# A change to a kernel

A Trainium2 kernel in raw Bass. Each change is traced through the code before it is run; then its result is given, and at the end why.

## The inputs

From the reference program:

~~~python
D_MODEL = 1024
BATCH = 1
SEQ = 512
DEPTH = 2
CHUNK = 64
N_A_LAYERS = DEPTH // 2
N_B_LAYERS = DEPTH - N_A_LAYERS
POOL_WINDOWS = (2, 4, 8, 16)
N_POOL_GROUPS = len(POOL_WINDOWS)
POOL_GROUP_DIM = D_MODEL // N_POOL_GROUPS
HEAD_DIM = 64
N_HEADS = D_MODEL // HEAD_DIM
N_KV_HEADS = N_HEADS // 8
GROUP = N_HEADS // N_KV_HEADS
WINDOW = 128
WINDOW_CHUNKS = WINDOW // CHUNK
ROPE_THETA = 10000.0
N_EXPERTS = 32
TOP_K = 4
D_FF = D_MODEL // 4
EXPERT_BLOCK = 512
SWIGLU_LIMIT = 7.0
SWIGLU_ALPHA = 1.702
LN_EPS = 1e-5
DEEPNORM_ALPHA = (2.0 * DEPTH) ** 0.25
DEEPNORM_BETA = (8.0 * DEPTH) ** -0.25
kernel_name = "yoco_pool_swa_sink_moe_deepnorm_trunk"
_drawn_inputs = setup_inputs
def setup_inputs(seed: int = 0) -> dict:
    key = jax.random.key(seed)
    ks = jax.random.split(key, 24)
    f32 = jnp.float32
    D = D_MODEL
    sd = D ** -0.5
    nrm = lambda k, shape, s: jax.random.normal(k, shape, f32) * s
    kv_dim = N_KV_HEADS * HEAD_DIM
    w_k = nrm(ks[10], (D, kv_dim), sd)
    w_v = nrm(ks[11], (D, kv_dim), sd * DEEPNORM_BETA)
    return {
        "x": nrm(ks[0], (BATCH, SEQ, D), 1.0),
        "c": nrm(ks[1], (BATCH, D), 1.0),
        "w_ada": nrm(ks[2], (DEPTH, D, 6 * D), sd),
        "b_ada": nrm(ks[3], (DEPTH, 6 * D), 0.01),
        "ln_g": 1.0 + nrm(ks[4], (DEPTH, 2, D), 0.05),
        "ln_b": nrm(ks[5], (DEPTH, 2, D), 0.01),
        "pool_w": nrm(ks[6], (N_A_LAYERS, N_POOL_GROUPS, POOL_GROUP_DIM, POOL_GROUP_DIM),
                       POOL_GROUP_DIM ** -0.5 * DEEPNORM_BETA),
        "pool_scale": 1.0 + nrm(ks[7], (N_A_LAYERS, D), 0.1),
        "w_kv_ada": nrm(ks[8], (D, 2 * D), sd),
        "b_kv_ada": nrm(ks[9], (2 * D,), 0.01),
        "w_kv": jnp.concatenate([w_k, w_v], axis=1),
        "w_q": nrm(ks[12], (N_B_LAYERS, D, N_HEADS * HEAD_DIM), sd),
        "w_o": nrm(ks[13], (N_B_LAYERS, N_HEADS * HEAD_DIM, D),
                    (N_HEADS * HEAD_DIM) ** -0.5 * DEEPNORM_BETA),
        "sinks": nrm(ks[14], (N_B_LAYERS, N_HEADS), 0.5),
        "w_router": nrm(ks[15], (DEPTH, D, N_EXPERTS), sd),
        "b_router": nrm(ks[16], (DEPTH, N_EXPERTS), 0.01),
        "w_up": nrm(ks[17], (DEPTH, N_EXPERTS, D, 2 * D_FF), sd),
        "b_up": nrm(ks[18], (DEPTH, N_EXPERTS, 2 * D_FF), 0.01),
        "w_down": nrm(ks[19], (DEPTH, N_EXPERTS, D_FF, D), D_FF ** -0.5 * DEEPNORM_BETA),
        "b_down": nrm(ks[20], (DEPTH, N_EXPERTS, D), 0.01),
    }
def setup_inputs(seed=0):
    import zlib
    import numpy as np
    out = dict(_drawn_inputs(seed))
    spreads = {}
    factors = {'b_ada': 2.686,
     'b_kv_ada': 33.487,
     'sinks': 8.0,
     'b_router': 2.999,
     'b_up': 8.0,
     'b_down': 7.217}
    for name, (base, spread) in spreads.items():
        noise = np.random.default_rng([zlib.crc32(name.encode()), seed]).standard_normal(out[name].shape)
        drawn = base * np.exp(spread * noise) if base else spread * noise
        out[name] = __import__('jax').numpy.asarray(drawn.astype(out[name].dtype))
    for name, factor in factors.items():
        out[name] = (out[name] * factor).astype(out[name].dtype)
    return out
~~~

## The kernel

This version passes the check below. Parts that the changes do not touch are left out, as marked.

~~~python
from contextlib import ExitStack
import concourse.bass as bass
import numpy as np
from concourse import mybir
F32 = mybir.dt.float32
BF16 = mybir.dt.bfloat16
I32 = mybir.dt.int32
U32 = mybir.dt.uint32
ALU = mybir.AluOpType
ACT = mybir.ActivationFunctionType
AX = mybir.AxisListType.X
P = 128
D = 1024
SEQ = 512
TILES = SEQ // P
KC = D // P
NE = 32
TOP = 4
FF = 256
KF = FF // P
UP = 2 * FF
# ... lines 22 to 26 left out
NCHUNK = SEQ // CHUNK
WINDOWS = (2, 4, 8, 16)
PG = D // len(WINDOWS)
# ... lines 30 to 35 left out
HALF = 512
RING = 4
SLOT = KC * UP + KF * D
VEC = 6
C_IDENT = 0
C_SLOT = C_IDENT + P
C_COS = C_SLOT + SEQ
C_SIN = C_COS + TILES * HD // 2
C_EXP = C_SIN + TILES * HD // 2
C_PART = C_EXP + NE
# ... lines 46 to 53 stand in the diff
    c[:, C_IDENT:C_IDENT + P] = np.eye(P)
    c[:, C_SLOT:C_SLOT + SEQ] = np.arange(SEQ)
    pos = np.arange(SEQ, dtype=np.float32)
    inv = (np.float32(10000.0) ** (-np.arange(0, HD, 2, dtype=np.float32) / HD)).astype(np.float32)
    ang = (pos[:, None] * inv[None, :]).astype(np.float32)
    for at, f in ((C_COS, np.cos), (C_SIN, np.sin)):
        c[:, at:at + TILES * HD // 2] = f(ang).reshape(TILES, P, HD // 2).transpose(1, 0, 2).reshape(P, -1)
    c[:, C_EXP:C_EXP + NE] = np.arange(NE)
    c[:, C_PART] = p
    for i in range(TILES):
        c[:, C_VAL + 4 * i] = TOP * p
        c[:, C_VAL + 4 * i + 1] = TOP * P * i
        c[:, C_VAL + 4 * i + 3] = -NO_ROW
    c[:, C_SEL:C_SEL + NE] = (p[:, None] % NE) == np.arange(NE)
    before = (p[:, None] <= p[None, :]).astype(np.float32)
    pool = np.zeros((P, len(WINDOWS), 2, REACH), np.float32)
    t = np.arange(REACH)
    for g, w in enumerate(WINDOWS):
        inside = (t[None, :] >= p[:, None]) & (t[None, :] < p[:, None] + w)
        for first in (0, 1):
            count = np.minimum(t + 1, w) if first else np.full(REACH, w)
            pool[:, g, first] = np.where(inside, 1.0 / count.astype(np.float32), 0.0) - (t[None, :] == p[:, None])
# ... lines 76 to 104 left out
def build(nc, x, c, w_ada, b_ada, ln_g, ln_b, pool_w, pool_scale, w_kv_ada, b_kv_ada, w_kv,
# ... lines 106 to 120 left out
    with ctx:
        def sb(name, shape, dt=F32):
            return ctx.enter_context(nc.sbuf_tensor(name, shape, dt))
        def sem(name):
            return ctx.enter_context(nc.semaphore(name))
        h_dram = [nc.dram_tensor(f"h_rows{l}", [SEQ, D], F32, kind="Internal").ap() for l in range(2)]
        y_dram = [nc.dram_tensor(f"y_rows{l}", [NO_ROW, D], F32, kind="Internal").ap() for l in range(2)]
        ring = sb("ring", [P, RING * SLOT])
        xres = sb("xres", [P, TILES, D])
        big1 = sb("big1", [P, TILES * D])
        big2 = sb("big2", [P, TILES * D])
        vec = sb("vec", [P, VEC, D])
        lnp = sb("lnp", [P, 2, D])
        work = sb("work", [P, 4, D])
        spare = sb("spare", [P, 1536])
        cst = sb("cst", [P, C_ALL])
        bf_tri = sb("bf_tri", [P, P], BF16)
        bf_ones = sb("bf_ones", [P, P], BF16)
        bf_sel = sb("bf_sel", [3 * NE, NE], BF16)
        bup3 = sb("bup3", [3 * NE, UP], BF16)
        rank = sb("rank", [P, TILES, NE])
        vals = sb("vals", [P, TILES, NE, 4], BF16)
        wr = sb("wr", [P, KC, NE])
        c_col = sb("c_col", [P, KC])
        c_sig = sb("c_sig", [P, KC])
        br = sb("br", [P, 2, NE])
        sink = sb("sink", [P, 8])
        stat = sb("stat", [P, 2, 2, 6])
        mv = sb("mv", [P, 2, 8])
        tiny = sb("tiny", [P, 64])
        top8 = sb("top8", [P, TILES, 8])
        gate = sb("gate", [P, TILES, TOP])
        gsum = sb("gsum", [P, 3 * TILES])
        blk_col = sb("blk_col", [P, 2])
# ... lines 155 to 163 stand in the diff
        k_t = big2[:, 0:KVH * SEQ].rearrange("p (h t) -> p h t", h=KVH)
        v_at = big2[:, 1024:1536].rearrange("p (i d) -> p i d", i=TILES)
        v_off = big2[:, 1536:2048].rearrange("p (i d) -> p i d", i=TILES)
        q_rope = big2[:, 2048:3072]
        o_t = big2[:, 3072:4096].rearrange("p (a t) -> p a t", a=NH // 2)
# ... lines 169 to 177 stand in the diff
        sig = work[:, 3, 768:1024]
        prob = lnp[:, 0, :].rearrange("p (g k) -> p g k", g=8)
        prob_t = lnp[:, 1, :]
        bd = spare[0:NE, 0:D]
        gate_t = spare[0:NE, D:D + SEQ]
        bup_f = spare[0:3 * NE, 0:UP]
        rope_a = spare[:, 0:512]
        rope_b = spare[:, 512:1024]
        k_dup = big2[:, 2048:3072].rearrange("p (i h d) -> p i h d", i=TILES, h=KVH)
# ... lines 187 to 198 left out
        ps = [ctx.enter_context(nc.psum_tensor(f"ps{i}", [P, 2, HALF], F32)) for i in range(4)]
        ident = cst[:, C_IDENT:C_IDENT + P]
        names = """const_landed c_landed before_landed x_landed misc_landed wr_landed vecs_landed lnp_landed
            bup_landed bdown_landed pscale_landed sigmoid_ready c_act_ready consts_cast ada_mm ada_ready
            hpool_ready pool_mm pool_t_ready poolmix_mm gate_scaled var_ready std_ready scale_ready zn_ready
            x_ready h_ready h_stored turn_mm h_t_ready logits_mm dve_chain mask_ready rank_mm blkcol_ready
# ... lines 205 to 218 stand in the diff
            return ring[:, r * SLOT:r * SLOT + cols]
        def wait_slot(eng, key):
            n = plan[key]
            eng.wait_ge(slot_landed[n % RING], 16 * uses(n))
# ... lines 223 to 229 left out
        for h in range(2):
            used_up[("w_q", 0, h)] = (s["q_mm"], TILES)
            used_up[("w_o", 0, h)] = (s["wo_mm"], TILES)
# ... lines 233 to 236 left out
        def _(sp):
            def wait_free(n):
# ... lines 239 to 241 left out
                if prior[0] == "expert":
                    end = sp.value_load(table[0:1, T_END + prior[2]:T_END + prior[2] + 1],
                                        min_val=1, max_val=48)
                    sp.wait_ge(m[prior[1]]["down_done"], end)
# ... lines 246 to 273 left out
            def load_vectors(keys):
                for key in keys:
                    src = b_kv_ada[:, key[1] * D:(key[1] + 1) * D] if key[0] == "kv" else \
                        b_ada[key[0]:key[0] + 1, key[1] * D:(key[1] + 1) * D]
                    sp.dma_start(vec[:, vslot[key], :], src.to_broadcast([P, D])).then_inc(s["vecs_landed"], 16)
            def load_norm(q):
                l, j = divmod(q, 2)
                sp.dma_start(lnp[:, 0, :], ln_g[l, j:j + 1].to_broadcast([P, D])).then_inc(s["lnp_landed"], 16)
                sp.dma_start(lnp[:, 1, :], ln_b[l, j:j + 1].to_broadcast([P, D])).then_inc(s["lnp_landed"], 16)
# ... lines 283 to 288 left out
            def store_h(l):
                for i in range(TILES):
# ... lines 291 to 294 left out
                    sp.dma_start(h_dram[l][i * P:(i + 1) * P, :], h_tile[v % 2]).then_inc(s["h_stored"], 16)
            def expert_loads(l, following):
# ... lines 297 to 299 left out
                def pass_on(r, turn):
                    sp.wait_ge(slot_landed[r], turn * 16 + (base[r] + 16))
                    sp.sem_inc(m[l]["up_weights_landed"], 1)
                    sp.wait_ge(down_landed[r], turn * 16 + (base_down[r] + 16))
                    sp.sem_inc(m[l]["weights_landed"], 1)
                pass_on(0, 0)
                sp.wait_ge(s["table_ready"], l + 1)
                with sp.Fori(0, NE // RING - 1) as turn:
                    for r in range(RING):
                        pass_on((r + 1) % RING, turn + (r + 1) // RING)
                        e = turn * RING + r
                        end = sp.value_load(table[0:1, bass.ds(e + T_END, 1)], min_val=1, max_val=48)
                        sp.wait_ge(m[l]["down_done"], end)
# ... lines 313 to 316 left out
                    if following:
                        load_static(following[r])
            def collect(l):
                for i in range(TILES):
# ... lines 321 to 328 stand in the diff
            items = sorted(plan, key=plan.get)
            first = [k for k in items if plan[k] < expert_start[0]]
            mid = [k for k in items if plan[k] > expert_start[0]]
            sp.dma_start(c_col[:, :], c.rearrange("b (p k) -> p (b k)", k=KC)).then_inc(s["c_landed"], 16)
            for k in first[:2]:
# ... lines 334 to 337 left out
            for k in first[2:4]:
                load_static(k)
            sp.dma_start(work[:, 0, 0:P], before).then_inc(s["before_landed"], 16)
            sp.dma_start(work[:, 1, :], pool_scale.to_broadcast([P, D])).then_inc(s["pscale_landed"], 16)
# ... lines 342 to 347 left out
            for k in first[4:]:
# ... lines 349 to 377 left out
            sp.wait_ge(s["z_ready"], 2 * TILES)
# ... lines 379 to 384 left out
            for i in range(TILES):
                sp.wait_ge(s["x_ready"], 3 * TILES + i + 1)
                sp.dma_start(out[0, i * P:(i + 1) * P, :], xres[:, i, :]).then_inc(s["out_stored"], 16)
            sp.wait_ge(s["out_stored"], 16 * TILES)
        @block.gpsimd
        def _(pool):
# ... lines 391 to 463 stand in the diff
        @block.tensor
        def _(pe):
            def ada(key):
                g = ada_at[key]
                skey = ("kv_ada", 0, key[1]) if key[0] == "kv" else ("ada", key[0], key[1])
                w = slot_view(plan[skey], KC * HALF)
# ... lines 470 to 472 left out
                for k in range(KC):
                    mm = pe.matmul(ps[3][:, g % 2, :], c_sig[:, k:k + 1].to_broadcast([P, P]),
                                   w[:, k * HALF:(k + 1) * HALF], start=(k == 0), stop=(k == KC - 1))
                    if k == KC - 1:
                        mm.then_inc(s["ada_mm"], 1)
            def turn(v):
# ... lines 479 to 481 left out
                for k in range(KC):
                    mm = pe.transpose(ps[v % 2][:, k // 4, (k % 4) * P:(k % 4 + 1) * P],
                                      h_tile[v % 2][:, k:D:KC], ident)
# ... lines 485 to 499 left out
            def ranks(l):
# ... lines 501 to 511 left out
                for j in range(2):
                    mm = pe.matmul(ps[3][0:1, 0, 256 + 64 * j:320 + 64 * j], blk_col[:, j:j + 1], ident[:, 0:64],
                                   start=True, stop=True)
                mm.then_inc(s["blkrow_mm"], 1)
            def turn_gates(l):
                pe.wait_ge(s["gcol_ready"], l + 1)
                for i in range(TILES):
                    mm = pe.transpose(ps[2][0:NE, 0, i * P:(i + 1) * P], pick_col[:, i, :], ident)
                mm.then_inc(s["gcol_mm"], 1)
            def experts(l):
                q = m[l]
                T, Y, U, A, J = ps[0], ps[1], ps[2][:, 0, :], ps[2][:, 1, 0:256], ps[3][:, 0, 0:4]
                pe.wait_ge(s["table_ready"], l + 1)
                pe.wait_ge(s["gate_t_ready"], l + 1)
                pe.wait_ge(s["bup_ready"], l + 1)
                def places(b):
                    e = pe.value_load(table[0:1, bass.ds(b + T_EXPERT, 1)], min_val=0, max_val=NE - 1)
                    pe.wait_ge(q["onehot_ready"], b + 1)
                    for i in range(TILES):
# ... lines 531 to 548 stand in the diff
                    pe.wait_ge(q["weights_landed"], e + 1)
# ... lines 550 to 563 stand in the diff
                        for k in range(KF):
                            mm = pe.matmul(Y[:, h, :], aT[:, k, :], ring[:, bass.ds(at + k * D + h * HALF, HALF)],
                                           start=(k == 0), stop=(k == KF - 1))
                    mm.then_inc(q["down_done"], 1)
                def turn_a(b):
                    pe.wait_ge(q["a_ready"], b + 1)
# ... lines 570 to 598 stand in the diff
            def down_bias(l, i):
                pe.wait_ge(s["bdown_landed"], 16 * (l + 1))
                if i >= 2:
                    pe.wait_ge(s["combined"], TILES * l + i - 1)
                for h in range(2):
                    mm = pe.matmul(ps[i % 2][:, h, :], gate_t[:, i * P:(i + 1) * P], bd[:, h * HALF:(h + 1) * HALF],
# ... lines 605 to 610 left out
            pw = ring[:, pool_n * SLOT:pool_n * SLOT + KC * PG].rearrange("p (a n) -> p a n", a=KC)
            pmat = ring[:, pool_n * SLOT + KC * PG:pool_n * SLOT + KC * PG + 8 * REACH].rearrange(
# ... lines 613 to 626 left out
            for i in range(TILES):
                if i == 0:
                    pe.wait_ge(s["pool_t_ready"], KC)
                if i >= 2:
                    pe.wait_ge(s["z_ready"], i - 1)
# ... lines 632 to 639 left out
            pe.wait_ge(s["z_ready"], TILES)
# ... lines 641 to 711 left out
            def values(n):
# ... lines 713 to 715 left out
                if n >= 2 and n % 2 == 0:
                    pe.wait_ge(s["z_ready"], TILES + n // 2)
# ... lines 718 to 721 left out
                if n >= 1:
                    pe.wait_ge(s["o_t_ready"], n)
# ... lines 724 to 726 left out
                for kh in range(KVH):
                    for par in range(2):
                        at = (par * 2 + kh) * 2 * P
# ... lines 730 to 733 left out
            def project(i):
# ... lines 735 to 737 left out
                pe.wait_ge(s["o_t_ready"], 2 * i + 2)
# ... lines 739 to 743 left out
                mm.then_inc(s["wo_mm"], 1)
# ... lines 745 to 759 left out
        def _(act):
            copy = ACT.Copy
# ... lines 762 to 770 left out
            def norm(q):
                for step in range(TILES + 1):
                    if step < TILES:
                        norm_std(q, step)
                    if step >= 1:
                        norm_apply(q, step - 1)
            def turned(v, used):
# ... lines 778 to 780 left out
                act.activation(h_t[v % 2].rearrange("p k t -> p (k t)"),
                               ps[v % 2][:, :, :].rearrange("p a b -> p (a b)"), copy).then_inc(s["h_t_ready"], 1)
# ... lines 783 to 787 left out
            def gates(l):
# ... lines 789 to 792 left out
                ins.then_inc(s["gexp_ready"], 1)
                act.wait_ge(s["gcol_mm"], l + 1)
                act.activation(gate_t, ps[2][0:NE, 0, :], copy).then_inc(s["gate_t_ready"], 1)
# ... lines 796 to 803 stand in the diff
                    act.activation(sig, glu, ACT.Sigmoid, scale=SIG_ALPHA).then_inc(q["sig_ready"], 1)
# ... lines 805 to 839 stand in the diff
                act.wait_ge(s["pool_mm"], k + 1)
                act.activation(pooled_t[:, k, :], ps[(k % 4) // 2][:, k % 2, :], copy).then_inc(s["pool_t_ready"], 1)
            norm(0)
# ... lines 843 to 848 left out
            for i in range(TILES):
                act.wait_ge(s["k_turn_mm"], i + 1)
                act.activation(k_t[:, :, i * P:(i + 1) * P],
                               ps[2][:, i % 2, 256:512].rearrange("p (h t) -> p h t", h=KVH), copy
# ... lines 853 to 862 left out
            for n in range(NCHUNK):
# ... lines 864 to 876 left out
                act.activation(prob_t, ps[0][:, :, :].rearrange("p a b -> p (a b)"), copy).then_inc(s["p_t_ready"], 1)
                act.wait_ge(s["pv_mm"], n + 1)
                if n >= 2 and n % 2 == 0:
                    act.wait_ge(s["wo_mm"], n // 2)
                act.activation(o_t[:, :, (n % 2) * CHUNK:(n % 2 + 1) * CHUNK],
                               ps[1][:, 0, :].rearrange("p (a t) -> p a t", a=NH // 2), copy
                               ).then_inc(s["o_t_ready"], 1)
# ... lines 884 to 889 left out
        def _(dve):
            chain = [0]
            def step(ins):
                chain[0] += 1
                ins.then_inc(s["dve_chain"], 1)
            def settle():
                dve.wait_ge(s["dve_chain"], chain[0])
            def link(ins):
                step(ins)
                settle()
            def ada(key):
# ... lines 901 to 905 left out
                dve.scalar_tensor_tensor(out=dst, in0=ps[3][:, g % 2, :], scalar=one, in1=dst,
                                         op0=ALU.add, op1=ALU.add).then_inc(s["ada_ready"], 1)
# ... lines 908 to 926 left out
            def affine(q, i):
# ... lines 928 to 931 left out
                dve.tensor_tensor(xres[:, i, :], xres[:, i, :], lnp[:, 1, :], ALU.add).then_inc(s["x_ready"], 1)
            def features(v, i, sc, sh):
# ... lines 934 to 942 left out
                dve.tensor_tensor(h_tile[v % 2], h_tile[v % 2], vec[:, sh, :], ALU.add).then_inc(s["h_ready"], 1)
# ... lines 944 to 962 left out
            def route(l):
# ... lines 964 to 984 left out
                link(dve.scalar_tensor_tensor(out=t0, in0=pick[:, :, 2, :], scalar=2.0, in1=pick[:, :, 1, :],
                                              op0=ALU.mult, op1=ALU.add))
                link(dve.scalar_tensor_tensor(out=vals[:, :, :, 2], in0=pick[:, :, 3, :], scalar=3.0, in1=t0,
                                              op0=ALU.mult, op1=ALU.add))
# ... lines 989 to 992 left out
                step(dve.tensor_scalar(rank[:, :, :], t0, -1.0, None, ALU.add))
                count, ends, reached = (blocks[:, j, :] for j in range(3))
                link(dve.tensor_scalar(count, totals, float(P), 1.0, ALU.is_gt, ALU.add))
                for j in (2, 3):
                    link(dve.scalar_tensor_tensor(out=count, in0=totals, scalar=float(j * P), in1=count,
                                                  op0=ALU.is_gt, op1=ALU.add))
                link(dve.tensor_tensor_scan(ends, bf_ones[:, 0:NE], count, 0.0, ALU.mult, ALU.add))
                part = cst[:, C_PART:C_PART + 1]
                link(dve.tensor_scalar(reached, ends, part, None, ALU.is_le))
                step(dve.tensor_reduce(blk_col[:, 0:1], reached, AX, ALU.add))
                link(dve.tensor_tensor(reached, reached, count, ALU.mult))
                link(dve.tensor_reduce(blk_col[:, 1:2], reached, AX, ALU.add))
                step(dve.tensor_scalar(blk_col[:, 0:1], blk_col[:, 0:1], float(NE - 1), None, ALU.min))
                link(dve.tensor_scalar(blk_col[:, 1:2], blk_col[:, 1:2], -1.0, part, ALU.mult, ALU.add))
# ... lines 1007 to 1013 stand in the diff
                dve.wait_ge(s["gexp_ready"], l + 1)
                link(dve.reciprocal(gsum[:, 2 * TILES:3 * TILES], gsum[:, TILES:2 * TILES]))
                link(dve.tensor_tensor(gate[:, :, :], gate[:, :, :],
                                       gsum[:, 2 * TILES:3 * TILES].unsqueeze(2).to_broadcast([P, TILES, TOP]),
                                       ALU.mult))
                for i in range(TILES):
                    step(dve.tensor_tensor(pick_g[:, i, :, :], pick[:, i, :, :],
                                           gate[:, i, :].unsqueeze(2).to_broadcast([P, TOP, NE]), ALU.mult))
                settle()
                step(dve.tensor_tensor(pick_col, pick_g[:, :, 0, :], pick_g[:, :, 1, :], ALU.add))
                link(dve.tensor_tensor(t0, pick_g[:, :, 2, :], pick_g[:, :, 3, :], ALU.add))
                dve.tensor_tensor(pick_col, pick_col, t0, ALU.add).then_inc(s["gcol_ready"], 1)
            def experts(l):
                q = m[l]
                T, Y, U, J = ps[0], ps[1], ps[2][:, 0, :], ps[3][:, 0, 0:4]
                def rows(b, ring_at):
                    dve.wait_ge(q["place_mm"], b + 1)
                    dve.tensor_reduce(row_f[:, :], J, AX, ALU.add).then_inc(q["sum_ready"], 1)
                    dve.wait_ge(q["sum_ready"], b + 1)
# ... lines 1033 to 1043 stand in the diff
                    dve.tensor_scalar(lin, U[:, 1:UP:2], LIMIT, -LIMIT, ALU.min, ALU.max).then_inc(q["lin_ready"], 1)
                    dve.wait_ge(q["lin_ready"], b + 1)
                    dve.wait_ge(q["glu_ready"], b + 1)
                    dve.scalar_tensor_tensor(out=lin, in0=lin, scalar=1.0, in1=glu, op0=ALU.add, op1=ALU.mult
                                             ).then_inc(q["gl_ready"], 1)
                def finish_a(b):
# ... lines 1050 to 1090 stand in the diff
                dve.wait_ge(s["bdown_mm"], TILES * l + i + 1)
                dve.scalar_tensor_tensor(out=y[:, 0, :], in0=y[:, 0, :], scalar=gate[:, i, 0:1],
                                         in1=ps[i % 2][:, :, :].rearrange("p a b -> p (a b)"),
                                         op0=ALU.mult, op1=ALU.add).then_inc(s["dve_chain"], 1)
                chain[0] += 1
                settle()
                for k in range(1, TOP):
                    link(dve.scalar_tensor_tensor(out=y[:, 0, :], in0=y[:, k, :], scalar=gate[:, i, k:k + 1],
                                                  in1=y[:, 0, :], op0=ALU.mult, op1=ALU.add))
                link(dve.tensor_tensor(y[:, 0, :], y[:, 0, :], vec[:, 5, :], ALU.mult))
                dve.scalar_tensor_tensor(out=xres[:, i, :], in0=xres[:, i, :], scalar=ALPHA, in1=y[:, 0, :],
                                         op0=ALU.mult, op1=ALU.add).then_inc(s["combined"], 1)
                dve.wait_ge(s["combined"], TILES * l + i + 1)
            def add_mixed(q, i, psum, temp, done):
                dve.wait_ge(*done)
                link(dve.tensor_tensor(temp, psum[:, :, :].rearrange("p a b -> p (a b)"), vec[:, 2, :], ALU.mult))
                dve.scalar_tensor_tensor(out=xres[:, i, :], in0=xres[:, i, :], scalar=ALPHA, in1=temp,
                                         op0=ALU.mult, op1=ALU.add).then_inc(s["z_ready"], 1)
                dve.wait_ge(s["z_ready"], q // 2 * TILES + i + 1)
            def rope(out1, out2, x1, x2, cos, sin, ta, tb):
                step(dve.tensor_tensor(ta, x1, cos, ALU.mult))
# ... lines 1112 to 1127 left out
            dve.tensor_copy(bf_tri[:, :], work[:, 0, 0:P]).then_inc(s["consts_cast"], 1)
# ... lines 1129 to 1135 left out
            for i in range(TILES):
                link(dve.tensor_tensor(h_pool[:, i, :], xres[:, i, :], vec[:, 1, :], ALU.mult))
                dve.tensor_tensor(h_pool[:, i, :], h_pool[:, i, :], vec[:, 0, :], ALU.add).then_inc(s["hpool_ready"], 1)
# ... lines 1139 to 1142 left out
            dve.tensor_tensor(vec[:, 2, :], vec[:, 2, :], work[:, 1, :], ALU.mult).then_inc(s["gate_scaled"], 1)
# ... lines 1144 to 1192 left out
            for n in range(NCHUNK):
                keys = CHUNK if n == 0 else P
                rows = ps[2 + n % 2][:, :, :].rearrange("p a (g k) -> p (a g) k", g=4)
# ... lines 1196 to 1244 left out
~~~

## The check

Each version is built for the chip and then run in the instruction-level simulator with its race detector on. The run must end, and the outputs must be finite and agree with the reference within bounds. A version can fail by a data race, a semaphore race, a deadlock, NaN or inf, wrong values, a read of memory that it has not written, or a refusal by the build. The simulator fills memory that was never written with NaN and refuses most reads of bytes that still belong to an earlier tile.

## Change 1, to the kernel above

~~~diff
--- before.py
+++ after.py
@@ -46,8 +46,9 @@
 C_VAL = C_PART + 1
 C_SEL = C_VAL + 4 * TILES
 C_ALL = C_SEL + NE
+PEELED = 4
 NO_ROW = TOP * SEQ
-T_EXPERT, T_PLACE, T_END, T_LAST, T_ALL = 0, 64, 128, 160, 161
+T_EXPERT, T_PLACE, T_END, T_LAST, T_PAIR, T_ALL = 0, 64, 128, 160, 161, 162
 def constants():
     p = np.arange(P)
     c = np.zeros((P, C_ALL), np.float32)
@@ -155,9 +156,9 @@
         table = sb("table", [1, T_ALL], I32)
         row_f = sb("row_f", [P, 1])
         row_i = sb("row_i", [P, 1], I32)
-        gather_at = sb("gather_at", [P, 1], I32)
-        scatter_ring = sb("scatter_ring", [P, 4], I32)
-        scatter_at = sb("scatter_at", [P, 1], I32)
+        gather_at = sb("gather_at", [P, 2], I32)
+        scatter_ring = sb("scatter_ring", [P, 8], I32)
+        scatter_at = sb("scatter_at", [P, 2], I32)
         h_pool = big1[:, :].rearrange("p (i d) -> p i d", i=TILES)
         q_t = big1[:, :].rearrange("p (n a t) -> p n a t", n=NCHUNK, a=NH // 2)
         pooled_t = big2[:, :].rearrange("p (k t) -> p k t", k=KC)
@@ -169,9 +170,9 @@
         y_in = [b[:, :].rearrange("p (k d) -> p k d", k=TOP) for b in (big1, big2)]
         h_tile = [work[:, 0, :], work[:, 1, :]]
         h_t = [work[:, 2 + b, :].rearrange("p (k t) -> p k t", k=KC) for b in range(2)]
-        xg = work[:, 0, :]
-        y_sb = work[:, 1, :]
-        xT = work[:, 2, :].rearrange("p (k t) -> p k t", k=KC)
+        xg = [work[:, 0, :], big2[:, 0:D]]
+        y_sb = [work[:, 1, :], big2[:, D:2 * D]]
+        xT = [r.rearrange("p (k t) -> p k t", k=KC) for r in (work[:, 2, :], big2[:, 2 * D:3 * D])]
         aT = work[:, 3, 0:256].rearrange("p (k t) -> p k t", k=KF)
         glu = work[:, 3, 256:512]
         lin = work[:, 3, 512:768]
@@ -205,14 +206,19 @@
             blkrow_mm table_ready bup_ready neg_ready gexp_ready gates_ready gcol_ready gcol_mm gate_t_ready bdown_mm
             y_landed_a y_landed_b combined kv_mm k_rope_ready k_turn_mm k_t_ready v_ready voff_landed q_mm
             q_rope_ready q_turn_mm q_t_ready score_mm negm_ready prob_raw prob_ready p_turn_mm p_t_ready pv_mm
-            o_t_ready wo_mm z_ready xg_cleared out_stored""".split()
+            o_t_ready wo_mm z_ready xg_cleared out_stored sp_waited""".split()
         s = {n: sem(n) for n in names}
         slot_landed = [sem(f"slot_landed{r}") for r in range(RING)]
         down_landed = [sem(f"down_landed{r}") for r in range(RING)]
         moe_names = """up_weights_landed weights_landed pool_waited rank_taken onehot_ready place_mm sum_ready rowf_ready gather_at_ready
-            scatter_at_ready gathered xg_turned xT_act xT_dve up_done glu_ready lin_ready sig_ready gl_ready a_ready
-            a_turned aT_ready down_done y_act y_dve scatter_taken scattered""".split()
+            scatter_at_ready gathered_a gathered_b xg_turned xT_act xT_dve up_done glu_ready lin_ready sig_ready gl_ready a_ready
+            a_turned aT_ready down_done y_act y_dve scatter_taken scattered_a scattered_b""".split()
         m = [{n: sem(f"{n}{l}") for n in moe_names} for l in range(2)]
+        for q in m:
+            q["gathered"] = (q["gathered_a"], q["gathered_b"])
+            q["scattered"] = (q["scattered_a"], q["scattered_b"])
+        def moved(b, p):
+            return (b - p) * 8 + 16
         block = ctx.enter_context(nc.Block())
         def slot_view(n, cols):
             r = n % RING
@@ -321,8 +327,12 @@
                     if i >= 2:
                         sp.wait_ge(s["combined"], TILES * l + i - 1)
                     elif i == 0:
-                        blocks_all = sp.value_load(table[0:1, T_END + NE - 1:T_END + NE], min_val=32, max_val=48)
-                        sp.wait_ge(m[l]["scattered"], blocks_all * 16)
+                        pair = sp.value_load(table[0:1, T_PAIR:T_PAIR + 1], min_val=15, max_val=23)
+                        for p in range(2):
+                            sp.wait_ge(m[l]["scattered"][p], pair * 16 + 16)
+                            sp.sem_inc(s["sp_waited"], 1)
+                            sp.wait_ge(m[l]["gathered"][p], pair * 16 + 32)
+                            sp.sem_inc(s["sp_waited"], 1)
                         load_norm(2 * l + 1)
                     sp.dma_start(y_in[i % 2], y_dram[l][TOP * P * i:TOP * P * (i + 1), :].rearrange(
                         "(p k) d -> p k d", k=TOP)).then_inc(s["y_landed_a" if i % 2 == 0 else "y_landed_b"], 16)
@@ -391,73 +401,68 @@
             def clear_rows(l):
                 pool.wait_ge(s["h_stored"], 16 * TILES * (l + 1))
                 pool.wait_ge(s["logits_mm"], TILES * (l + 1))
-                pool.memset(xg, 0.0).then_inc(s["xg_cleared"], 1)
-                pool.wait_ge(s["xg_cleared"], l + 1)
+                for r in xg:
+                    pool.memset(r, 0.0).then_inc(s["xg_cleared"], 1)
+                pool.wait_ge(s["xg_cleared"], 2 * (l + 1))
             def experts(l):
                 q = m[l]
-                pool.wait_ge(s["table_ready"], l + 1)
                 def pick_rows(b):
                     e = pool.value_load(table[0:1, bass.ds(b + T_EXPERT, 1)], min_val=0, max_val=NE - 1)
                     n = pool.value_load(table[0:1, bass.ds(b + T_PLACE, 1)], min_val=0, max_val=TILES - 1)
                     pool.tensor_copy(rank_now, rank[:, :, bass.ds(e, 1)].rearrange("p i o -> p (i o)")
                                      ).then_inc(q["rank_taken"], 1)
                     pool.tensor_copy(place_now, cst[:, bass.ds(n * P + C_SLOT, P)]).then_inc(q["rank_taken"], 1)
-                def compare_rows():
+                    pool.wait_ge(q["rank_taken"], b * 2 + 2)
+                    pool.sem_inc(q["pool_waited"], 1)
                     for i in range(TILES):
                         ins = pool.tensor_scalar(onehot[:, i, :], place_now, rank_now[:, i:i + 1], None, ALU.is_equal)
                     ins.then_inc(q["onehot_ready"], 1)
-                def gather(b):
+                def gather(b, p):
+                    pool.wait_ge(q["gather_at_ready"], b + 1)
+                    pool.sem_inc(q["pool_waited"], 1)
                     pool.indirect_dma_start(
-                        out=xg, out_offset=None, in_=h_dram[l][:, :],
-                        in_offset=bass.IndirectOffsetOnAxis(ap=gather_at[:, 0:1], axis=0),
-                        bounds_check=SEQ - 1, oob_is_err=False).then_inc(q["gathered"], 16)
-                def scatter(b):
-                    pool.tensor_copy(scatter_at[:, :], scatter_ring[:, bass.ds(b % 4, 1)]).then_inc(q["scatter_taken"], 1)
-                def send():
+                        out=xg[p], out_offset=None, in_=h_dram[l][:, :],
+                        in_offset=bass.IndirectOffsetOnAxis(ap=gather_at[:, p:p + 1], axis=0),
+                        bounds_check=SEQ - 1, oob_is_err=False).then_inc(q["gathered"][p], 16)
+                def scatter(b, p, last_pair=None):
+                    pool.wait_ge(q["y_act"], b + 1)
+                    pool.wait_ge(q["y_dve"], b + 1)
+                    if last_pair is not None:
+                        pool.wait_ge(q["scattered"][p], last_pair * 16)
+                    elif not isinstance(b, int) or b >= 2:
+                        pool.wait_ge(q["scattered"][p], moved(b, p) - 16)
+                    pool.sem_inc(q["pool_waited"], 1)
+                    pool.tensor_copy(scatter_at[:, p:p + 1], scatter_ring[:, bass.ds(b % 8, 1)]
+                                     ).then_inc(q["scatter_taken"], 1)
+                    pool.wait_ge(q["scatter_taken"], b + 1)
+                    pool.sem_inc(q["pool_waited"], 1)
                     pool.indirect_dma_start(
-                        out=y_dram[l][:, :], out_offset=bass.IndirectOffsetOnAxis(ap=scatter_at[:, 0:1], axis=0),
-                        in_=y_sb, in_offset=None,
-                        bounds_check=NO_ROW - 1, oob_is_err=False).then_inc(q["scattered"], 16)
+                        out=y_dram[l][:, :], out_offset=bass.IndirectOffsetOnAxis(ap=scatter_at[:, p:p + 1], axis=0),
+                        in_=y_sb[p], in_offset=None,
+                        bounds_check=NO_ROW - 1, oob_is_err=False).then_inc(q["scattered"][p], 16)
+                def body(b, p):
+                    pool.wait_ge(q["xg_turned"], b + 1)
+                    gather(b + 2, p)
+                    pool.wait_ge(q["place_mm"], b + 3)
+                    pick_rows(b + 3)
+                    if not isinstance(b, int) or b >= 1:
+                        scatter(b - 1, 1 - p)
+                pool.wait_ge(s["table_ready"], l + 1)
                 pick_rows(0)
-                pool.wait_ge(q["rank_taken"], 2)
-                compare_rows()
                 pool.wait_ge(q["place_mm"], 1)
                 pick_rows(1)
-                pool.wait_ge(q["rank_taken"], 4)
-                compare_rows()
-                pool.wait_ge(q["gather_at_ready"], 1)
-                gather(0)
+                gather(0, 0)
                 pool.wait_ge(q["place_mm"], 2)
                 pick_rows(2)
-                pool.wait_ge(q["rank_taken"], 6)
-                compare_rows()
-                pool.wait_ge(q["gather_at_ready"], 2)
-                pool.wait_ge(q["xg_turned"], 1)
-                gather(1)
+                gather(1, 1)
+                for b in range(PEELED):
+                    body(b, b % 2)
                 last = pool.value_load(table[0:1, T_LAST:T_LAST + 1], min_val=31, max_val=47)
-                with pool.Fori(1, last + 1) as b:
-                    pool.wait_ge(q["gather_at_ready"], b + 2)
-                    pool.wait_ge(q["xg_turned"], b + 1)
-                    pool.sem_inc(q["pool_waited"], 1)
-                    gather(b + 1)
-                    pool.wait_ge(q["place_mm"], b + 2)
-                    pick_rows(b + 2)
-                    pool.wait_ge(q["rank_taken"], b * 2 + 6)
-                    pool.sem_inc(q["pool_waited"], 1)
-                    compare_rows()
-                    pool.wait_ge(q["y_act"], b)
-                    pool.wait_ge(q["y_dve"], b)
-                    pool.sem_inc(q["pool_waited"], 1)
-                    scatter(b - 1)
-                    pool.wait_ge(q["scatter_taken"], b)
-                    pool.sem_inc(q["pool_waited"], 1)
-                    send()
-                pool.wait_ge(q["y_act"], last + 1)
-                pool.wait_ge(q["y_dve"], last + 1)
-                scatter(last)
-                pool.wait_ge(q["scatter_taken"], last + 1)
-                pool.sem_inc(q["pool_waited"], 1)
-                send()
+                pair = pool.value_load(table[0:1, T_PAIR:T_PAIR + 1], min_val=15, max_val=23)
+                with pool.Fori(PEELED, last + 1, 2) as b:
+                    for p in range(2):
+                        body(b + p, p)
+                scatter(last, 1, last_pair=pair)
             for l in range(2):
                 clear_rows(l)
                 experts(l)
@@ -531,18 +536,18 @@
                         mm = pe.matmul(J, onehot[:, i, :], vals[:, i, bass.ds(e, 1), :].rearrange("p a v -> p (a v)"),
                                        start=(i == 0), stop=(i == TILES - 1))
                     mm.then_inc(q["place_mm"], 1)
-                def turn_rows(b, first=False):
-                    pe.wait_ge(q["gathered"], b * 16 + 16)
-                    if not first:
+                def turn_rows(b, p):
+                    pe.wait_ge(q["gathered"][p], moved(b, p))
+                    if not isinstance(b, int) or b >= 1:
                         pe.wait_ge(q["xT_act"], b)
                         pe.wait_ge(q["xT_dve"], b)
                     for k in range(KC):
-                        mm = pe.transpose(T[:, k // 4, (k % 4) * P:(k % 4 + 1) * P], xg[:, k:D:KC], ident)
+                        mm = pe.transpose(T[:, k // 4, (k % 4) * P:(k % 4 + 1) * P], xg[p][:, k:D:KC], ident)
                     mm.then_inc(q["xg_turned"], 1)
-                def up(b, first=False):
+                def up(b, p):
                     e = pe.value_load(table[0:1, bass.ds(b + T_EXPERT, 1)], min_val=0, max_val=NE - 1)
                     at = (e % RING) * SLOT
-                    if not first:
+                    if not isinstance(b, int) or b >= 1:
                         pe.wait_ge(q["lin_ready"], b)
                     pe.matmul(U, bf_sel[:, bass.ds(e, 1)].to_broadcast([3 * NE, P]), bup3[:, :],
                               start=True, stop=False)
@@ -550,14 +555,14 @@
                     pe.wait_ge(q["xT_act"], b + 1)
                     pe.wait_ge(q["xT_dve"], b + 1)
                     for k in range(KC):
-                        mm = pe.matmul(U, xT[:, k, :], ring[:, bass.ds(at + k * UP, UP)],
+                        mm = pe.matmul(U, xT[p][:, k, :], ring[:, bass.ds(at + k * UP, UP)],
                                        start=False, stop=(k == KC - 1))
                     mm.then_inc(q["up_done"], 1)
-                def down(b, first=False):
+                def down(b):
                     e = pe.value_load(table[0:1, bass.ds(b + T_EXPERT, 1)], min_val=0, max_val=NE - 1)
                     at = (e % RING) * SLOT + KC * UP
                     pe.wait_ge(q["aT_ready"], b + 1)
-                    if not first:
+                    if not isinstance(b, int) or b >= 1:
                         pe.wait_ge(q["y_act"], b)
                         pe.wait_ge(q["y_dve"], b)
                     for h in range(2):
@@ -570,29 +575,25 @@
                     for k in range(KF):
                         mm = pe.transpose(A[:, k * P:(k + 1) * P], lin[:, k:FF:KF], ident)
                     mm.then_inc(q["a_turned"], 1)
-                places(0)
-                pe.wait_ge(q["sum_ready"], 1)
-                places(1)
-                turn_rows(0, first=True)
-                up(0, first=True)
-                pe.wait_ge(q["sum_ready"], 2)
-                places(2)
-                turn_rows(1)
-                turn_a(0)
+                def body(b, p):
+                    up(b, p)
+                    pe.wait_ge(q["sum_ready"], b + 3)
+                    places(b + 3)
+                    turn_rows(b + 1, 1 - p)
+                    if not isinstance(b, int) or b >= 1:
+                        down(b - 1)
+                    turn_a(b)
+                for b in range(3):
+                    if b:
+                        pe.wait_ge(q["sum_ready"], b)
+                    places(b)
+                turn_rows(0, 0)
+                for b in range(PEELED):
+                    body(b, b % 2)
                 last = pe.value_load(table[0:1, T_LAST:T_LAST + 1], min_val=31, max_val=47)
-                up(1)
-                pe.wait_ge(q["sum_ready"], 3)
-                places(3)
-                turn_rows(2)
-                down(0, first=True)
-                turn_a(1)
-                with pe.Fori(2, last + 1) as b:
-                    up(b)
-                    pe.wait_ge(q["sum_ready"], b + 2)
-                    places(b + 2)
-                    turn_rows(b + 1)
-                    down(b - 1)
-                    turn_a(b)
+                with pe.Fori(PEELED, last + 1, 2) as b:
+                    for p in range(2):
+                        body(b + p, p)
                 down(last)
                 pe.wait_ge(q["y_act"], last + 1)
                 pe.wait_ge(q["y_dve"], last + 1)
@@ -796,8 +797,11 @@
             def experts(l):
                 q = m[l]
                 T, Y, A = ps[0], ps[1], ps[2][:, 1, 0:256]
-                def copy_rows(b):
-                    act.activation(xT[:, 0:4, :].rearrange("p k t -> p (k t)"), T[:, 0, :], copy
+                def copy_rows(b, p):
+                    act.wait_ge(q["xg_turned"], b + 1)
+                    if not isinstance(b, int) or b >= 2:
+                        act.wait_ge(q["up_done"], b - 1)
+                    act.activation(xT[p][:, 0:4, :].rearrange("p k t -> p (k t)"), T[:, 0, :], copy
                                    ).then_inc(q["xT_act"], 1)
                 def gate_up(b):
                     act.wait_ge(q["glu_ready"], b + 1)
@@ -805,35 +809,29 @@
                 def copy_a(b):
                     act.wait_ge(q["a_turned"], b + 1)
                     act.activation(aT.rearrange("p k t -> p (k t)"), A, copy).then_inc(q["aT_ready"], 1)
-                def copy_y(b):
+                def copy_y(b, p, last_pair=None):
                     act.wait_ge(q["down_done"], b + 1)
-                    act.activation(y_sb[:, 0:HALF], Y[:, 0, :], copy).then_inc(q["y_act"], 1)
+                    if last_pair is not None:
+                        act.wait_ge(q["scattered"][p], last_pair * 16)
+                    elif not isinstance(b, int) or b >= 2:
+                        act.wait_ge(q["scattered"][p], moved(b, p) - 16)
+                    act.activation(y_sb[p][:, 0:HALF], Y[:, 0, :], copy).then_inc(q["y_act"], 1)
+                def body(b, p):
+                    gate_up(b)
+                    copy_rows(b + 1, 1 - p)
+                    if not isinstance(b, int) or b >= 1:
+                        copy_y(b - 1, 1 - p)
+                    copy_a(b)
                 act.wait_ge(s["table_ready"], l + 1)
-                act.wait_ge(s["xg_cleared"], l + 1)
+                copy_rows(0, 0)
+                for b in range(PEELED):
+                    body(b, b % 2)
                 last = act.value_load(table[0:1, T_LAST:T_LAST + 1], min_val=31, max_val=47)
-                act.wait_ge(q["xg_turned"], 1)
-                copy_rows(0)
-                gate_up(0)
-                act.wait_ge(q["xg_turned"], 2)
-                act.wait_ge(q["up_done"], 1)
-                copy_rows(1)
-                copy_a(0)
-                gate_up(1)
-                act.wait_ge(q["xg_turned"], 3)
-                act.wait_ge(q["up_done"], 2)
-                copy_rows(2)
-                copy_y(0)
-                copy_a(1)
-                with act.Fori(2, last + 1) as b:
-                    gate_up(b)
-                    act.wait_ge(q["xg_turned"], b + 2)
-                    act.wait_ge(q["up_done"], b + 1)
-                    copy_rows(b + 1)
-                    act.wait_ge(q["scattered"], (b - 1) * 16)
-                    copy_y(b - 1)
-                    copy_a(b)
-                act.wait_ge(q["scattered"], last * 16)
-                copy_y(last)
+                pair = act.value_load(table[0:1, T_PAIR:T_PAIR + 1], min_val=15, max_val=23)
+                with act.Fori(PEELED, last + 1, 2) as b:
+                    for p in range(2):
+                        body(b + p, p)
+                copy_y(last, 1, last_pair=pair)
             act.wait_ge(s["c_landed"], 16)
             act.activation(c_sig[:, :], c_col[:, :], ACT.Sigmoid).then_inc(s["sigmoid_ready"], 1)
             for k in range(KC):
@@ -1007,7 +1005,11 @@
                 dve.tensor_scalar(blk_col[:, 1:2], blk_col[:, 1:2], float(TILES - 1), None, ALU.min
                                   ).then_inc(s["blkcol_ready"], 1)
                 step(dve.tensor_copy(table[0:1, T_END:T_END + NE], ends[0:1, :]))
-                step(dve.tensor_scalar(table[0:1, T_LAST:T_LAST + 1], ends[0:1, NE - 1:NE], -1.0, None, ALU.add))
+                last = table[0:1, T_LAST:T_LAST + 1]
+                link(dve.tensor_scalar(last, ends[0:1, NE - 1:NE], -1.0, None, ALU.add))
+                link(dve.tensor_scalar(last, last, 1, None, ALU.bitwise_or))
+                link(dve.tensor_scalar(table[0:1, T_PAIR:T_PAIR + 1], last, 1, None, ALU.logical_shift_right))
+                link(dve.tensor_scalar(table[0:1, T_END + NE - 1:T_END + NE], last, 1.0, None, ALU.add))
                 dve.wait_ge(s["blkrow_mm"], l + 1)
                 settle()
                 dve.tensor_copy(table[0:1, 0:2 * 64], ps[3][0:1, 0, 256:384]).then_inc(s["table_ready"], 1)
@@ -1033,11 +1035,16 @@
                     dve.tensor_scalar(row_i[:, :], row_f[:, :], float(NO_ROW), None, ALU.add).then_inc(q["rowf_ready"], 1)
                     dve.wait_ge(q["rowf_ready"], b + 1)
                     dve.tensor_copy(scatter_ring[:, ring_at], row_i[:, :]).then_inc(q["scatter_at_ready"], 1)
-                def gather_rows(b):
-                    dve.tensor_scalar(gather_at[:, :], row_i[:, :], 2, None, ALU.logical_shift_right
+                def gather_rows(b, p):
+                    if not isinstance(b, int) or b >= 2:
+                        dve.wait_ge(q["gathered"][p], moved(b, p) - 16)
+                    dve.tensor_scalar(gather_at[:, p:p + 1], row_i[:, :], 2, None, ALU.logical_shift_right
                                       ).then_inc(q["gather_at_ready"], 1)
-                def copy_rows(b):
-                    dve.tensor_copy(xT[:, 4:8, :].rearrange("p k t -> p (k t)"), T[:, 1, :]).then_inc(q["xT_dve"], 1)
+                def copy_rows(b, p):
+                    dve.wait_ge(q["xg_turned"], b + 1)
+                    if not isinstance(b, int) or b >= 2:
+                        dve.wait_ge(q["up_done"], b - 1)
+                    dve.tensor_copy(xT[p][:, 4:8, :].rearrange("p k t -> p (k t)"), T[:, 1, :]).then_inc(q["xT_dve"], 1)
                 def clamp(b):
                     dve.wait_ge(q["up_done"], b + 1)
                     dve.tensor_scalar(glu, U[:, 0:UP:2], LIMIT, None, ALU.min).then_inc(q["glu_ready"], 1)
@@ -1050,41 +1057,36 @@
                     dve.wait_ge(q["sig_ready"], b + 1)
                     dve.wait_ge(q["gl_ready"], b + 1)
                     dve.tensor_tensor(lin, lin, sig, ALU.mult).then_inc(q["a_ready"], 1)
-                def copy_y(b):
+                def copy_y(b, p, last_pair=None):
                     dve.wait_ge(q["down_done"], b + 1)
-                    dve.tensor_copy(y_sb[:, HALF:D], Y[:, 1, :]).then_inc(q["y_dve"], 1)
+                    if last_pair is not None:
+                        dve.wait_ge(q["scattered"][p], last_pair * 16)
+                    elif not isinstance(b, int) or b >= 2:
+                        dve.wait_ge(q["scattered"][p], moved(b, p) - 16)
+                    dve.tensor_copy(y_sb[p][:, HALF:D], Y[:, 1, :]).then_inc(q["y_dve"], 1)
+                def body(b, p):
+                    clamp(b)
+                    if not isinstance(b, int):
+                        dve.wait_ge(q["scatter_taken"], b - 3)
+                    rows(b + 3, slice(b + 3, b + 4) if isinstance(b, int) else bass.ds((b + 3) % 8, 1))
+                    finish_a(b)
+                    gather_rows(b + 3, 1 - p)
+                    copy_rows(b + 1, 1 - p)
+                    if not isinstance(b, int) or b >= 1:
+                        copy_y(b - 1, 1 - p)
+                dve.wait_ge(s["xg_cleared"], 2 * (l + 1))
+                for b in range(3):
+                    rows(b, slice(b, b + 1))
+                    gather_rows(b, b % 2)
+                copy_rows(0, 0)
+                for b in range(PEELED):
+                    body(b, b % 2)
                 last = dve.value_load(table[0:1, T_LAST:T_LAST + 1], min_val=31, max_val=47)
-                dve.wait_ge(s["xg_cleared"], l + 1)
-                rows(0, slice(0, 1))
-                gather_rows(0)
-                rows(1, slice(1, 2))
-                dve.wait_ge(q["gathered"], 16)
-                gather_rows(1)
-                dve.wait_ge(q["xg_turned"], 1)
-                copy_rows(0)
-                for b in (0, 1):
-                    clamp(b)
-                    rows(b + 2, slice(b + 2, b + 3))
-                    dve.wait_ge(q["gathered"], 16 * (b + 2))
-                    gather_rows(b + 2)
-                    dve.wait_ge(q["xg_turned"], b + 2)
-                    copy_rows(b + 1)
-                    finish_a(b)
-                    if b:
-                        copy_y(0)
-                with dve.Fori(2, last + 1) as b:
-                    clamp(b)
-                    dve.wait_ge(q["scatter_taken"], b - 1)
-                    rows(b + 2, bass.ds((b + 2) % 4, 1))
-                    dve.wait_ge(q["gathered"], b * 16 + 32)
-                    gather_rows(b + 2)
-                    dve.wait_ge(q["xg_turned"], b + 2)
-                    copy_rows(b + 1)
-                    finish_a(b)
-                    dve.wait_ge(q["scattered"], (b - 1) * 16)
-                    copy_y(b - 1)
-                dve.wait_ge(q["scattered"], last * 16)
-                copy_y(last)
+                pair = dve.value_load(table[0:1, T_PAIR:T_PAIR + 1], min_val=15, max_val=23)
+                with dve.Fori(PEELED, last + 1, 2) as b:
+                    for p in range(2):
+                        body(b + p, p)
+                copy_y(last, 1, last_pair=pair)
             def combine(l, i):
                 y = y_in[i % 2]
                 dve.wait_ge(s["y_landed_a" if i % 2 == 0 else "y_landed_b"], 16 * (2 * l + i // 2 + 1))
~~~

### Trace

1. Hunks in order.
   - Constants: PEELED = 4 and a T_PAIR table cell.
   - Tiles: `gather_at` [P,2], `scatter_ring` [P,8], `scatter_at` [P,2].
   - Views: `xg`, `y_sb` and `xT` become pairs, the second members at `big2` columns 0:D, D:2D and 2D:3D.
   - Semaphores: `sp_waited`; `gathered` and `scattered` split by parity; `moved(b, p)`.
   - `collect`: waits on both parities of scattered and gathered.
   - Pool: clears both `xg`, gathers two ahead, picks three ahead, scatters by parity.
   - PE: places three ahead, xg[p] and xT[p]; `down` trails by one block.
   - ACT: same skew, with `copy_rows` and `copy_y` by parity.
   - Route: T_LAST is forced odd, T_PAIR is its half, and the last end becomes last + 1.
   - DVE: `rows(b + 3)`, ring modulo 8, `gather_rows` and `copy_rows` by parity.

2. Table arithmetic. Take 35 real blocks. `ends` at NE-1 is 35, so last = 34, `bitwise_or` 1 gives 35, the shift gives pair = 17, and the last end is 36. Each write is linked, and the earlier T_END copy is settled by the first `link`. The operands are int32 in SBUF with integer immediates; VectorE's raw-bit mode carries both the OR and the shift. The bounds 31..47, 15..23 and 48 hold. The largest index, last + 3 = 50, stays below 64.

3. Loop cover. PEELED runs 0..3 and `Fori(PEELED, last + 1, 2)` runs 4, 6, ..., 34 with p = 0, 1. Block 35 is the last, so trailing `copy_y(last, 1)` and `scatter(last, 1)` have the right parity. With an even count (say 36) last is 35 already and nothing is padded.

4. Counts. `moved(0,0)` = 16, `moved(1,1)` = 16, `moved(4,0)` = 48, `moved(5,1)` = 48: the third transfer of each parity. At the end with last = 35, gathers run to 37. Parity 0 has 0..36, 19 transfers; parity 1 has 1..37, 19 transfers. SP waits for 17*16+32 = 304 = 19*16. Scatters number 18 per parity, and the wait is 17*16+16 = 288. Both counts are exact.

5. Could two transfers meet one semaphore wait? `gather(b + 2, p)` waits for `xg_turned` b+1, which follows the gather of b. `scatter(b, p)` waits for `moved(b, p) - 16`, the completion of b-2. The last scatter waits pair*16 = 272, the 17 earlier odd scatters. One transfer is in flight per semaphore, so none is ambiguous.

6. Buffers in the middle trip, b = 10, p = 0.
   - `gather(12, 0)` overwrites xg[0] after turn 10.
   - `copy_rows(11, 1)` waits for `up_done` 10, so up(9), the last reader of xT[1], is done.
   - `copy_y(9, 1)` waits scattered[1] at moved(9,1)-16 = 64, which is scatters 1, 3, 5 and 7. y_sb[1] is free.
   - gather_at[:,1] for 13 is written after gather 11 lands.
   - Ring slot 13 % 8 = 5 last held block 5, and `scatter_taken` 7 covers it. At b = 5 slot 0 is reused after `scatter_taken` 2. The static slots are 0..6.

7. Single buffers. T is rewritten after `xT_act` and `xT_dve` b+1. U is rewritten after `lin_ready` b. `A` is rewritten after `down(b-1)` has waited `aT_ready` b. `lin` is rewritten by `clamp(b)` after up(b), which PE issues after turn_a(b-1), and matmuls complete in program order. `onehot` for b+3 waits `place_mm` b+3. J waits `sum_ready`. These close.

8. Deadlock? Pool body(b) posts onehot b+4 before waiting for y_act b. PE body(b) needs that onehot before `down(b - 1)`. The gather that PE needs for b+1 was issued in Pool body(b-1). DVE `gather_rows(b + 3)` waits for the gather of b+1, already issued. ACT `copy_a(b-1)` precedes body(b). In the prologue, gather_at 2 waits gathered[0] = 16 and Pool issues `gather(0, 0)` before `pick_rows(2)`. No cycle appears.

9. Is big2 free? `clear_rows` waits for `logits_mm`, issued on PE after the matmuls reading `pooled_t`, `k_t`, `q_rope` and `o_t`. The memset initialises xg[1] before any gather; xT[1] and y_sb[1] are fully written by ACT and DVE halves before use. `collect` writes y_in[1] = big2 only after every gather and scatter. The homes of `pick`, `pick_g` and `onehot` are in lines left out, so that overlap cannot be judged.

10. Weights of the padded block. `blk_col[:, 0:1]` at partition 35 counts 32 reached experts and is clipped to 31. T_END of expert 31 is now 36, so its ring slot is held until down 35. Closed for the slot.

11. What rows does the padded block name? `blk_col[:, 1:2]` = 35 minus the sum of all counts (35) = 0. Thus block 35 is expert 31, place 0, a repeat of expert 31's first block. If expert 31 has one block, that is block 34. Its scatter indices are the same valid rows, not the out-of-bounds NO_ROW. Values agree, since the same tokens and weights are used.

12. Are those writes ordered? Scatter 34 signals scattered[0]; scatter 35 waits y_act 36, y_dve 36 and scattered[1] 272. `copy_y(35, 1)` waits `down_done` and scattered[1] 272. None waits for scattered[0] at 288 before scatter 35. The only such wait is SP's, later. Both go out from the Pool queue, and the Trainium skill's DMA page says two DMAs through one queue or engine are not ordered in their writes. So both can write the same `y_dram` rows at once. The old code had one y_sb and waited for the previous scatter before refilling it, and it never scattered a padded block.

13. When does it occur? It needs an odd block total in either layer and tokens on expert 31 (with two blocks on that expert the repeated one is block 33, same parity and already ordered). The total is 32 plus the overflow blocks, unknown from the page, but two layers give two chances. If dynamic scatters are judged by the whole `y_dram`, all adjacent scatters already conflict.

14. Weighing. Counts, slots, waits and bounds close. The remaining fault is a write-write overlap in DRAM between the last even scatter and the padded odd scatter. The bytes are equal, so values would not show it; only the race detector would. The forecast is a data race, uncertain because of the unknown parity and how scatters through the same queue are judged. If it passes, the riskiest new access is the gather into xg[1] in big2, closed by `wait_ge(m[l]["gathered"][p], pair * 16 + 32)`.

Verdict before the run: it fails with a data race (chance of passing: 50 in 100).

### Result

The version passed the check.

## Why change 1 passed

A near version failed with a semaphore race:

~~~text
SemaphoreRace: PE (I-2181) waits for semaphore $188 gathered0 >= 16, which can be met by Pool (I-760) (incremented it to 16) and also by Pool (I-804) (incremented it to 32): on hardware the wait may pass after either.
~~~

From that version to this one (the hunks that bear on the fault; 5 others are left out):

~~~diff
--- before.py
+++ after.py
@@ -207,12 +207,17 @@
             y_landed_a y_landed_b combined kv_mm k_rope_ready k_turn_mm k_t_ready v_ready voff_landed q_mm
             q_rope_ready q_turn_mm q_t_ready score_mm negm_ready prob_raw prob_ready p_turn_mm p_t_ready pv_mm
-            o_t_ready wo_mm z_ready xg_cleared out_stored""".split()
+            o_t_ready wo_mm z_ready xg_cleared out_stored sp_waited""".split()
         s = {n: sem(n) for n in names}
         slot_landed = [sem(f"slot_landed{r}") for r in range(RING)]
         down_landed = [sem(f"down_landed{r}") for r in range(RING)]
         moe_names = """up_weights_landed weights_landed pool_waited rank_taken onehot_ready place_mm sum_ready rowf_ready gather_at_ready
-            scatter_at_ready gathered xg_turned xT_act xT_dve up_done glu_ready lin_ready sig_ready gl_ready a_ready
-            a_turned aT_ready down_done y_act y_dve scatter_taken scattered""".split()
+            scatter_at_ready gathered_a gathered_b xg_turned xT_act xT_dve up_done glu_ready lin_ready sig_ready gl_ready a_ready
+            a_turned aT_ready down_done y_act y_dve scatter_taken scattered_a scattered_b""".split()
         m = [{n: sem(f"{n}{l}") for n in moe_names} for l in range(2)]
+        for q in m:
+            q["gathered"] = (q["gathered_a"], q["gathered_b"])
+            q["scattered"] = (q["scattered_a"], q["scattered_b"])
+        def moved(b, p):
+            return (b - p) * 8 + 16
         block = ctx.enter_context(nc.Block())
         def slot_view(n, cols):
@@ -323,7 +328,10 @@
                         sp.wait_ge(s["combined"], TILES * l + i - 1)
                     elif i == 0:
-                        last = sp.value_load(table[0:1, T_LAST:T_LAST + 1], min_val=31, max_val=47)
-                        sp.wait_ge(m[l]["scattered"], last * 16 + 16)
-                        sp.wait_ge(m[l]["gathered"], last * 16 + 48)
+                        pair = sp.value_load(table[0:1, T_PAIR:T_PAIR + 1], min_val=15, max_val=23)
+                        for p in range(2):
+                            sp.wait_ge(m[l]["scattered"][p], pair * 16 + 16)
+                            sp.sem_inc(s["sp_waited"], 1)
+                            sp.wait_ge(m[l]["gathered"][p], pair * 16 + 32)
+                            sp.sem_inc(s["sp_waited"], 1)
                         load_norm(2 * l + 1)
                     sp.dma_start(y_in[i % 2], y_dram[l][TOP * P * i:TOP * P * (i + 1), :].rearrange(
@@ -416,10 +424,12 @@
                         out=xg[p], out_offset=None, in_=h_dram[l][:, :],
                         in_offset=bass.IndirectOffsetOnAxis(ap=gather_at[:, p:p + 1], axis=0),
-                        bounds_check=SEQ - 1, oob_is_err=False).then_inc(q["gathered"], 16)
-                def scatter(b, p):
+                        bounds_check=SEQ - 1, oob_is_err=False).then_inc(q["gathered"][p], 16)
+                def scatter(b, p, last_pair=None):
                     pool.wait_ge(q["y_act"], b + 1)
                     pool.wait_ge(q["y_dve"], b + 1)
-                    if not isinstance(b, int) or b >= 2:
-                        pool.wait_ge(q["scattered"], (b - 1) * 16)
+                    if last_pair is not None:
+                        pool.wait_ge(q["scattered"][p], last_pair * 16)
+                    elif not isinstance(b, int) or b >= 2:
+                        pool.wait_ge(q["scattered"][p], moved(b, p) - 16)
                     pool.sem_inc(q["pool_waited"], 1)
                     pool.tensor_copy(scatter_at[:, p:p + 1], scatter_ring[:, bass.ds(b % 8, 1)]
@@ -430,5 +440,5 @@
                         out=y_dram[l][:, :], out_offset=bass.IndirectOffsetOnAxis(ap=scatter_at[:, p:p + 1], axis=0),
                         in_=y_sb[p], in_offset=None,
-                        bounds_check=NO_ROW - 1, oob_is_err=False).then_inc(q["scattered"], 16)
+                        bounds_check=NO_ROW - 1, oob_is_err=False).then_inc(q["scattered"][p], 16)
                 def body(b, p):
                     pool.wait_ge(q["xg_turned"], b + 1)
@@ -527,5 +538,5 @@
                     mm.then_inc(q["place_mm"], 1)
                 def turn_rows(b, p):
-                    pe.wait_ge(q["gathered"], b * 16 + 16)
+                    pe.wait_ge(q["gathered"][p], moved(b, p))
                     if not isinstance(b, int) or b >= 1:
                         pe.wait_ge(q["xT_act"], b)
@@ -799,8 +810,10 @@
                     act.wait_ge(q["a_turned"], b + 1)
                     act.activation(aT.rearrange("p k t -> p (k t)"), A, copy).then_inc(q["aT_ready"], 1)
-                def copy_y(b, p):
+                def copy_y(b, p, last_pair=None):
                     act.wait_ge(q["down_done"], b + 1)
-                    if not isinstance(b, int) or b >= 2:
-                        act.wait_ge(q["scattered"], (b - 1) * 16)
+                    if last_pair is not None:
+                        act.wait_ge(q["scattered"][p], last_pair * 16)
+                    elif not isinstance(b, int) or b >= 2:
+                        act.wait_ge(q["scattered"][p], moved(b, p) - 16)
                     act.activation(y_sb[p][:, 0:HALF], Y[:, 0, :], copy).then_inc(q["y_act"], 1)
                 def body(b, p):
@@ -1023,5 +1038,5 @@
                 def gather_rows(b, p):
                     if not isinstance(b, int) or b >= 2:
-                        dve.wait_ge(q["gathered"], (b - 1) * 16)
+                        dve.wait_ge(q["gathered"][p], moved(b, p) - 16)
                     dve.tensor_scalar(gather_at[:, p:p + 1], row_i[:, :], 2, None, ALU.logical_shift_right
                                       ).then_inc(q["gather_at_ready"], 1)
@@ -1043,8 +1058,10 @@
                     dve.wait_ge(q["gl_ready"], b + 1)
                     dve.tensor_tensor(lin, lin, sig, ALU.mult).then_inc(q["a_ready"], 1)
-                def copy_y(b, p):
+                def copy_y(b, p, last_pair=None):
                     dve.wait_ge(q["down_done"], b + 1)
-                    if not isinstance(b, int) or b >= 2:
-                        dve.wait_ge(q["scattered"], (b - 1) * 16)
+                    if last_pair is not None:
+                        dve.wait_ge(q["scattered"][p], last_pair * 16)
+                    elif not isinstance(b, int) or b >= 2:
+                        dve.wait_ge(q["scattered"][p], moved(b, p) - 16)
                     dve.tensor_copy(y_sb[p][:, HALF:D], Y[:, 1, :]).then_inc(q["y_dve"], 1)
                 def body(b, p):
~~~

The tightest place is the new lookahead. Pool issues `gather(0, 0)` and then `gather(1, 1)` with no wait for the first to land, while PE's `turn_rows(0, 0)` waits for 16.

In the near version both gathers incremented one `gathered`. The message says the wait for `gathered0 >= 16` can be met by I-760 or by I-804, likely gathers 0 and 1.

This version uses `.then_inc(q["gathered"][p], 16)` and waits on `q["gathered"][p]` for `moved(b, p)`, where `moved` is `(b - p) * 8 + 16`. Blocks 0 and 1 each need 16 on separate semaphores, and block 2 needs 32 on the first.

The next gather of a parity follows `pool.wait_ge(q["xg_turned"], b + 1)`. That turn itself waited for the earlier gather of the parity, so one transfer is in flight per semaphore. Scatters are split alike: from block 2 on each waits for `moved(b, p) - 16`, and the last for `last_pair * 16`.

The deciding rule is in the message. The Trainium skill's DMA page agrees: two DMAs in flight on one semaphore can fill the count before the first has landed. With last = 35 and pair = 17, SP's final waits are 288 and 304, equal to 18 scatters and 19 gathers of each parity.

The trace in hindsight. Step 5 closed the real risk correctly. Steps 12 to 14 turned the forecast wrong. Step 12 found that no wait orders scatter 34 before scatter 35 ("None waits for scattered[0] at 288"), and step 14 made this a reported race, although step 13 had noted that the block parity was unknown.

The overlap needs an odd block total and a single nonempty block on expert 31. The run passed, so likely neither layer meets this, and scatters are not judged by the whole `y_dram`: by step 13 all adjacent scatters would then conflict. The passing version still contains the pattern.

Steps 11 and 14 already held that the padded block repeats expert 31, place 0, so both scatters carry the same bytes to the same rows. An effect on values is therefore unlikely in either order (not run on a chip). `bitwise_or` also adds nothing when the total is even.

Step 14 named the gather into `big2` as the riskiest access. The riskier one was the wait on a gather with its neighbour in flight, closed by the `[p]` index on `gathered`.

To carry over. When a change puts a second DMA in flight, check for every wait that each increment it does not count is ordered after the wait or after the increments it counts, and recount the thresholds per parity. Weigh a conditional overlap below a fault that is certain on every run.
